# A change to a kernel

A Trainium2 kernel in raw Bass. Each change is traced through the code before it is run; then its result is given, and at the end why.

## The inputs

From the reference program:

~~~python
D_MODEL = 1024
BATCH = 1
SEQ = 512
DEPTH = 1
GRID_W = 64
N_MEM = 256
D_HYENA = 512
HYENA_GROUPS = 8
HYENA_ORDER = 2
SHORT_CONV = 3
FILTER_BANDS = 16
FILTER_EMB = 1 + 2 * FILTER_BANDS
FILTER_FF = 64
DECAY_TARGET = 1e-2
FAST_DECAY_PCT = 0.3
SLOW_DECAY_PCT = 1.5
N_Q_HEADS = 8
N_KV_HEADS = 2
HEAD_DIM = 64
D_ATTN = N_Q_HEADS * HEAD_DIM
D_KV = N_KV_HEADS * HEAD_DIM
Q_BLOCK = 128
ROPE_THETA = 10000.0
D_MIX = D_HYENA + D_ATTN
D_IN = (HYENA_ORDER + 1) * D_HYENA + D_ATTN + 2 * D_KV
MEM_HEADS = 4
MEM_HEAD_DIM = 128
D_MEM_ATTN = MEM_HEADS * MEM_HEAD_DIM
N_GROUPS = 4
EXPERTS_PER_GROUP = 4
N_EXPERTS = N_GROUPS * EXPERTS_PER_GROUP
TOP_K = 2
D_EXPERT = 512
EPS = 1e-6
kernel_name = 'hybrid_hyena_gqa_hmoe_encoder'
~~~

The reference program's inputs, by name, type and shape:

~~~text
x: float32 [1, 512, 1024]
mem: float32 [1, 256, 1024]
norm_mix: float32 [1, 1024]
w_in: float32 [1, 1024, 2304]
hyena_short_w: float32 [1, 3, 1536]
hyena_short_b: float32 [1, 1536]
filt_w1: float32 [1, 33, 64]
filt_b1: float32 [1, 64]
filt_w2: float32 [1, 64, 64]
filt_b2: float32 [1, 64]
filt_w3: float32 [1, 64, 2048]
filt_sin_freq: float32 [1, 2, 64]
hyena_skip: float32 [1, 2, 512]
attn_q_norm: float32 [1, 64]
attn_k_norm: float32 [1, 64]
out_norm_hyena: float32 [1, 512]
out_norm_attn: float32 [1, 512]
w_out: float32 [1, 1024, 1024]
norm_xattn: float32 [1, 1024]
norm_mem: float32 [1, 1024]
w_q_mem: float32 [1, 1024, 512]
w_k_mem: float32 [1, 1024, 512]
w_v_mem: float32 [1, 1024, 512]
mem_q_norm: float32 [1, 128]
mem_k_norm: float32 [1, 128]
w_o_mem: float32 [1, 512, 1024]
norm_moe: float32 [1, 1024]
w_router_grp: float32 [1, 1024, 4]
b_router_grp: float32 [1, 4]
w_router_exp: float32 [1, 1024, 16]
b_router_exp: float32 [1, 16]
w_gate: float32 [1, 16, 1024, 512]
w_up: float32 [1, 16, 1024, 512]
w_down: float32 [1, 16, 512, 1024]
~~~

## The kernel

This version passes the check below. Parts that the changes do not touch are left out, as marked.

~~~python
from contextlib import ExitStack
import numpy as np
import concourse.bass as bass
from concourse import mybir
F32 = mybir.dt.float32
F32R = mybir.dt.float32r
I32 = mybir.dt.int32
ALU = mybir.AluOpType
ACT = mybir.ActivationFunctionType
AX = mybir.AxisListType
P = 128
T, D = 512, 1024
TT, KT = T // P, D // P
# ... lines 14 to 17 left out
HALF = T // 2
NQ, NKV, HD = 8, 2, 64
MH, MHD = 4, 128
NG, EPG = 4, 4
NE = NG * EPG
FE = 512
FB, FF = 33, 64
EPS = 1e-6
NB = 28
MAXB = 24
SPARE = 2 * T
# ... lines 29 to 34 stand in the diff
COLS = {}
_at = 0
for _name, _n in (("norm_mix", KT), ("norm_xattn", KT), ("norm_mem", KT), ("norm_moe", KT),
                  ("short_w", 3 * 12), ("short_b", 12), ("skip", 2 * CT), ("hyena_norm", CT),
# ... lines 39 to 42 left out
ROWS = {}
_at = 0
for _name, _n in (("gq", HD), ("gk", HD), ("gmq", MHD), ("gmk", MHD), ("b_router", NG + NE),
                  ("first4", 4), ("expert", NE), ("extra", 8)):
# ... lines 47 to 90 left out
def build(nc, a, out, rec_dram, xn_dram, y_dram):
    with ExitStack() as ctx:
        base = nc.sbuf_base + (-nc.sbuf_base) % 64
        used = []
        def at(name, kb, shape, dt=F32):
            return nc.alloc_sbuf_tensor_at(name, shape, dt, offset=base + int(kb * KB))
# ... lines 97 to 119 left out
        dft = at("dft", 104, [P, 2, 4, HALF])
        idft = at("idft", 112, [P, 2, 4, HALF])
# ... lines 122 to 141 left out
        x2 = at("x2", 120, [P, TT, D])
        yT_hi = at("yT_hi", 136, [P, KT, T], F32R)
        yT_lo = at("yT_lo", 64, [P, KT, T], F32R)
# ... lines 145 to 150 left out
        xn = at("xn", 80, [P, TT, D])
        mq = at("mq", 152, [P, TT, 512])
        mqT = at("mqT", 160, [P, MH, T])
        mpT = at("mpT", 176, [P, MH, MT, T])
# ... lines 155 to 166 stand in the diff
        meta_i = at("meta_i", 185, [P, 2, 2], I32)
        meta_g = at("meta_g", 185.125, [P, 2, 1])
        gather_i = at("gather_i", 185.25, [P, 2, 1], I32)
        e_tab = at("e_tab", 185.5, [1, 32], I32)
        slot_i = at("slot_i", 186, [P, 2, TT], I32)
        wr = at("wr", 187, [P, KT, NG + NE])
        rec = at("rec", 188, [P, 2, TT, 4])
# ... lines 174 to 176 left out
        ident = at("ident", 201, [P, P])
        ones = at("ones", 201.5, [P, P])
        blk = at("blk", 202, [P, P])
        tri = at("tri", 202.5, [P, P])
        small = at("small", 203, [P, 400])
        banks = [ctx.enter_context(nc.psum_tensor(f"bank{b}", [P, 512], F32)) for b in range(8)]
        def sem(name):
            return ctx.enter_context(nc.semaphore(name))
        jobs = psum_jobs()
        number, place, uses = {}, {}, [0] * 8
        turn, first_s = 0, jobs.index(("S", 0))
        last_s = max(n for n, j in enumerate(jobs) if j[0] == "PT")
        for n, j in enumerate(jobs):
            if j[0] == "O":
                b = 6 + j[1] % 2
            else:
                number[j] = len(number)
                span = 6 if first_s <= n <= last_s else 8
                b, turn = turn % span, (turn + 1) % span
# ... lines 196 to 199 left out
        def bank(job):
            return banks[place[job][0]]
        def wait_filled(eng, job):
            eng.wait_ge(filled, number[job] + 1)
        def free(ins, job):
            ins.then_inc(freed[place[job][0]], 1)
        def wait_freed(eng, job):
            eng.wait_ge(freed[place[job][0]], place[job][1] + 1)
        def open_bank(pe, job):
            b, use = place[job]
# ... lines 210 to 216 stand in the diff
        ring_used = sem("ring_used")
        s_hi = sem("hi_ready")
        s_xn = sem("xn_ready")
        s_arg = sem("mlp_arg_ready")
# ... lines 221 to 256 left out
        s_r4 = sem("route_expert_exp")
        s_oh = sem("onehots_ready")
        s_slot = sem("slots_ready")
        s_scat = sem("records_scattered")
# ... lines 261 to 274 stand in the diff
        s_out = sem("stored")
        waited_pool, waited_sp = sem("waited_pool"), sem("waited_sp")
        def col(name, i=0, n=P):
            c = COLS[name] + i
            return cols[0:n, c:c + 1]
        def row(name):
            lo, hi = ROWS[name]
            return rows[:, lo:hi]
        w_in = a["w_in"][0].rearrange("(t p) n -> p t n", p=P)
# ... lines 284 to 303 left out
        def wait_used(eng, n):
# ... lines 305 to 307 left out
            else:
                eng.wait_ge(ring_used, sum(last_piece[p[0]] != m for m, p in enumerate(pieces[:n + 1])))
# ... lines 310 to 320 left out
        def _(sp_):
# ... lines 322 to 325 left out
            sp_.dma_start(cols[:], a["cols"]).then_inc(ld["cols"], 16)
            sp_.dma_start(zemb[:], a["zemb"]).then_inc(ld["zemb"], 16)
            sp_.dma_start(w1[:], a["filt_w1"][0]).then_inc(ld["w12"], 16)
            sp_.dma_start(w2[:], a["filt_w2"][0]).then_inc(ld["w12"], 16)
            x_src = a["x"][0].rearrange("(i p) d -> p i d", p=P)
            for n, m in enumerate((ident, ones, blk, tri)):
                sp_.dma_start(m[:], a["mats"][:, n, :]).then_inc(ld["mats"], 16)
            sp_.dma_start(mem_raw[:], a["mem"][0].rearrange("(j p) d -> p j d", p=P)).then_inc(ld["mem"], 16)
            for n in range(NSLOT):
                load_piece(n)
            for i in range(TT):
                sp_.dma_start(x_in[:, i, :], x_src[:, i, :]).then_inc(ld["x"], 16)
            sp_.dma_start(w3[:], a["filt_w3"][0]).then_inc(ld["w3"], 16)
            sp_.dma_start(decay[:], a["decay"]).then_inc(ld["decay"], 16)
            sp_.dma_start(dft[:], a["dft"]).then_inc(ld["dft"], 16)
            sp_.dma_start(rows[:], a["rows"]).then_inc(ld["rows"], 16)
            sp_.dma_start(rope[:], a["rope"]).then_inc(ld["rope"], 16)
            sp_.dma_start(idft[:], a["idft"]).then_inc(ld["idft"], 16)
            sp_.dma_start(rec_dram, a["rec_init"]).then_inc(ld["rec0"], 16)
            for n in range(NSLOT, len(pieces)):
                load_piece(n)
                if n == last_piece["kv"] + NSLOT:
                    wait_freed(sp_, ("inv", 1, CT - 1))
                    sp_.wait_ge(s_z, 2 * CT)
                    for i in range(TT):
                        sp_.dma_start(x2[:, i, :], x_src[:, i, :]).then_inc(ld["x2"], 16)
            views = [wg_v, wu_v, wd_v]
            def slot_view(s):
                return slot[s][:].rearrange("p (t n) -> p t n", t=(8, 8, 4)[s % 3])
            wait_freed(sp_, ("mk", MT - 1))
            wait_freed(sp_, ("mv", MT - 1))
# ... lines 357 to 362 stand in the diff
            sp_.wait_ge(s_store, 16 * TT)
            for s in range(3, 6):
                sp_.dma_start(slot_view(s), views[s - 3][:, 1]).then_inc(w_ld[s], 16)
            sp_.wait_ge(s_scat, 16 * 2 * TT)
# ... lines 367 to 382 stand in the diff
            for i in range(TT):
                for r in range(2):
                    sp_.dma_start(y_back[:, r, i, :], y_dram[r * T + i * P:r * T + (i + 1) * P, :])\
                        .then_inc(ld["back"], 16)
            for i in range(TT):
                sp_.wait_ge(s_fin, 2 * (i + 1))
                sp_.dma_start(out[0, i * P:(i + 1) * P, :], x2[:, i, :]).then_inc(s_out, 16)
            sp_.wait_ge(s_out, 16 * TT)
        @block.gpsimd
        def _(pool):
            steps = [0]
            def link(ins):
                steps[0] += 1
                ins.then_inc(pchain, 1)
                pool.wait_ge(pchain, steps[0])
            def filter_parts(o, t):
# ... lines 399 to 402 left out
                pool.tensor_tensor(sum_diff[o][:, 1, t, :], fwd, bwd, ALU.subtract).then_inc(s_spdm, 1)
            def spec_parts(o, f):
                pool.wait_ge(s_ke, 2 * o + f + 1)
                for c in range(2):
                    pool.tensor_tensor(spec[:, o, f, c, :], ep[:, c, :], ep[:, 2 + c, :], ALU.add)
                    last = pool.tensor_tensor(spec[:, o, f, 2 + c, :], ep[:, c, :], ep[:, 2 + c, :], ALU.subtract)
                last.then_inc(s_kab, 1)
# ... lines 410 to 433 left out
            for i in range(TT):
                pool.wait_ge(s_xn, TT + 3 + i + 1)
                pool.dma_start(xn_dram[i * P:(i + 1) * P, :], xn[:, i, :]).then_inc(s_store, 16)
            pool.wait_ge(ld["rec0"], 16)
            pool.wait_ge(s_slot, 1)
            for r in range(2):
                for i in range(TT):
                    pool.indirect_dma_start(rec_dram, bass.IndirectOffsetOnAxis(ap=slot_i[:, r, i:i + 1], axis=0),
                                            rec[:, r, i, :], None).then_inc(s_scat, 16)
            pool.wait_ge(ld["rec"], 16)
            pool.wait_ge(s_store, 16 * TT)
            pool.wait_ge(s_tab, 1)
# ... lines 446 to 452 stand in the diff
                    .then_inc(s_meta, 1)
            def gather(b, q):
                if not isinstance(b, int) or b >= 2:
                    pool.wait_ge(s_t, 2 * b - 2)
                pool.tensor_copy(gather_i[:, q, :], rec_sb[:, bass.ds(b, 1), 0:1].rearrange("p b c -> p (b c)"))\
                    .then_inc(s_gi, 1)
                pool.wait_ge(s_gi, b + 1)
                pool.sem_inc(waited_pool, 1)
                pool.indirect_dma_start(hg[q][:], None, xn_dram,
# ... lines 462 to 468 stand in the diff
                pool.sem_inc(waited_pool, 1)
                pool.indirect_dma_start(y_dram, bass.IndirectOffsetOnAxis(ap=meta_i[:, q, 0:1], axis=0),
                                        eo[q][:], None).then_inc(s_sc[q], 16)
            gather(0, 0)
# ... lines 473 to 478 left out
            nb = pool.value_load(e_tab[0:1, 31:32], min_val=0, max_val=MAXB - NE) + NE
            with pool.Fori(2, nb, 2) as b:
# ... lines 481 to 487 left out
            for q in range(2):
                pool.wait_ge(s_gath[q], (nb + 2) * 8)
        @block.scalar
        def _(act):
            steps = [0]
            def link(ins):
                steps[0] += 1
                ins.then_inc(achain, 1)
                act.wait_ge(achain, steps[0])
            def sine(j, dst):
                act.wait_ge(s_arg, j + 1)
                act.activation(dst[:], mlp_arg[:], ACT.Sin).then_inc(s_sin, 1)
            fb_flat = at("junk", 192, [P, D])[:]
            eps = small[:, 395:396]
            def rms(src, first, n, count):
                for i in range(n):
                    act.activation(fb_flat, src[:, i, :], ACT.Square, accum_out=small[:, first + i:first + i + 1])\
                        .then_inc(s_sq, 1)
                    act.wait_ge(s_sq, count - n + i + 1)
                act.activation(small[:, 16 + first:16 + first + n], small[:, first:first + n], ACT.Sqrt,
                               bias=eps, scale=1.0 / D).then_inc(s_rms, 1)
            act.wait_ge(ld["cols"], 16)
# ... lines 510 to 516 left out
            def head_rms(first, n, width, count):
                act.wait_ge(s_ms, count)
                act.activation(small[:, first:first + n], small[:, first:first + n], ACT.Sqrt, bias=eps,
                               scale=1.0 / width).then_inc(s_hrms, 1)
            def weight_hi(lo, n):
                for m in range(lo, lo + n):
# ... lines 523 to 525 left out
                    act.activation(w_hi[m % NSLOT][:], w_raw[m % NSLOT][:], ACT.Copy).then_inc(s_wh, 1)
            def split_hi(job, dst, scale=1.0):
                wait_filled(act, job)
                act.activation(dst, bank(job)[:], ACT.Copy, scale=scale).then_inc(s_hi, 1)
            def centre_tap(lo):
                for c in range(lo, lo + 4):
                    job = ("u", c)
                    wait_filled(act, job)
                    act.activation(u[:, c, :].rearrange("p (two m) -> p two m", two=2),
                                   bank(job)[:].rearrange("p (m two) -> p two m", two=2), ACT.Identity,
                                   bias=col("short_b", c), scale=col("short_w", 12 + c)).then_inc(s_conv, 1)
# ... lines 537 to 571 left out
            act.wait_ge(ld["x"], 16 * TT)
            rms(x_in, 4, TT, TT)
            act.wait_ge(ld["mem"], 16)
# ... lines 575 to 579 left out
            act.wait_ge(s_xn, TT + 1)
# ... lines 581 to 601 left out
            act.wait_ge(ld["rows"], 16)
            act.activation(row("gq"), row("gq"), ACT.Copy, scale=HD ** -0.5).then_inc(s_gq, 1)
# ... lines 604 to 652 left out
            def gqa_exp(s):
# ... lines 654 to 657 left out
                free(act.activation(pr[:, s % NPR, :], bank(("S", s))[:], ACT.Exp, bias=small[:, 100 + s:101 + s],
                                    scale=small[:, c0:c0 + 1],
# ... lines 660 to 677 left out
            def x_norm_squares(first, jobkey, count):
                for i in range(TT):
# ... lines 680 to 683 left out
                    act.wait_ge(s_sq, count + i + 1)
                    act.activation(small[:, 16 + first + i:17 + first + i], small[:, first + i:first + i + 1], ACT.Sqrt,
                                   bias=eps, scale=1.0 / D).then_inc(s_rms, 1)
# ... lines 687 to 691 left out
            act.wait_ge(s_xn, TT + 2)
# ... lines 693 to 699 left out
            def mem_exp(s):
# ... lines 701 to 704 left out
                for c in range(2):
                    ins = act.activation(pr[:, s % NPR, c * NM:(c + 1) * NM], bank(("MS", s))[:, c * NM:(c + 1) * NM], ACT.Exp,
                                         bias=small[:, 180 + 2 * s + c:181 + 2 * s + c],
                                         scale=small[:, 40 + MH * i + 2 * hp + c:41 + MH * i + 2 * hp + c],
                                         accum_out=small[:, 200 + 2 * s + c:201 + 2 * s + c])
                free(ins, ("MS", s))
            def mem_pt(s):
# ... lines 712 to 714 left out
                free(act.activation(mpT[:, 2 * hp:2 * hp + 2, :, i * P:(i + 1) * P],
                                    bank(job)[:].rearrange("p (h t n) -> p h t n", h=2, t=MT), ACT.Copy), job)
# ... lines 717 to 725 left out
            for k in range(0, KT, 2):
                wait_filled(act, ("hT", 2, k))
                free(act.activation(hT[:, k, :], bank(("hT", 2, k))[:], ACT.Copy, scale=col("norm_moe", k)), ("hT", 2, k))
            x_norm_squares(12, "wom", 10)
            act.wait_ge(s_r1, 1)
# ... lines 731 to 777 stand in the diff
            def link(ins):
                steps[0] += 1
                ins.then_inc(dchain, 1)
                dve.wait_ge(dchain, steps[0])
            def range_reduce(j):
# ... lines 783 to 786 left out
                link(dve.tensor_scalar(mlp_arg[:], bank(job)[0:FF, :], col("b1" if j == 0 else "b2", 0, FF),
                                       col("freq", j, FF), ALU.add, ALU.mult))
                link(dve.tensor_scalar(mlp_k[:], mlp_arg[:], 1.0 / (2 * np.pi), 12582912.0, ALU.mult, ALU.add))
                link(dve.tensor_scalar(mlp_k[:], mlp_k[:], 12582912.0, None, ALU.subtract))
                hi = 6.28125
                link(dve.scalar_tensor_tensor(mlp_arg[:], mlp_k[:], -hi, mlp_arg[:], ALU.mult, ALU.add))
                link(dve.scalar_tensor_tensor(mlp_arg[:], mlp_k[:], -(2 * np.pi - hi), mlp_arg[:], ALU.mult, ALU.add))
                dve.tensor_scalar(mlp_arg[:], mlp_arg[:], float(np.float32(-3.1415925)), float(np.float32(3.1415925)),
                                  ALU.max, ALU.min).then_inc(s_arg, 1)
            dve.wait_ge(ld["cols"], 16)
            def weight_lo(lo, n):
                for m in range(lo, lo + n):
                    dve.wait_ge(s_wh, m + 1)
                    slot_ = m % NSLOT
# ... lines 801 to 820 left out
            for i in range(TT):
                dve.tensor_scalar(x_in[:, i, :], x_in[:, i, :], small[:, 20 + i:21 + i], None, ALU.mult).then_inc(s_xn, 1)
            dve.wait_ge(s_rms, 2)
            dve.reciprocal(small[:, 16:18], small[:, 16:18]).then_inc(s_xn, 1)
# ... lines 825 to 830 left out
            dve.wait_ge(ld["decay"], 16)
            def filters(o, t):
# ... lines 833 to 836 left out
                if o == 0 and t == 1:
                    dve.wait_ge(s_hi, KT // 2)
# ... lines 839 to 923 left out
            def pointwise(o, f):
# ... lines 925 to 932 left out
                dve.tensor_tensor(ab[:, 3, :], ep[:, 1, :], ep[:, 3, :], ALU.subtract).then_inc(s_b, 1)
# ... lines 934 to 950 left out
                dve.tensor_tensor(s_[:, 3, :], ep[:, 2, :], ab[:, 1, :], ALU.subtract).then_inc(s_ab, 1)
# ... lines 952 to 987 left out
            dve.wait_ge(ld["rows"], 16)
            dve.wait_ge(ld["rope"], 16)
# ... lines 990 to 1047 left out
            def hyena_norm(c):
# ... lines 1049 to 1052 left out
                def pairs(ap):
# ... lines 1054 to 1104 left out
            dve.wait_ge(ld["x2"], 16 * TT)
# ... lines 1106 to 1115 left out
            dve.reciprocal(small[:, 24:28], small[:, 24:28]).then_inc(s_xn, 1)
# ... lines 1117 to 1155 left out
            for k in range(1, KT, 2):
                job = ("hT", 2, k)
                wait_filled(dve, job)
                free(dve.tensor_scalar(hT[:, k, :], bank(job)[:], col("norm_moe", k), None, ALU.mult), job)
            def R(lo, n):
                return rt[:, lo:lo + n]
            def R3(lo, w, n=TT):
                return rt[:, lo:lo + n * w].rearrange("p (t w) -> p t w", w=w)
            def bc(x, w):
                return x.unsqueeze(2).to_broadcast([P, TT, w])
# ... lines 1166 to 1173 stand in the diff
            for i in range(TT):
                ins = dve.scalar_tensor_tensor(lg[:, i, :], bank(job)[:, i * 20:(i + 1) * 20], small[:, 28 + i:29 + i],
                                               row("b_router"), ALU.mult, ALU.add)
            free(ins, job)
            wait_freed(dve, job)
            gl = lg[:, :, 0:NG]
            link(dve.tensor_reduce(R(80, 4), gl, AX.X, ALU.max))
            dve.tensor_tensor(R3(84, 4), gl, bc(R(80, 4), 4), ALU.subtract).then_inc(s_r1, 1)
            first4 = row("first4").unsqueeze(1).to_broadcast([P, TT, 4])
            def first_only(dst, x, top, scratch, scratch1):
                link(dve.tensor_tensor(dst, x, bc(top, 4), ALU.is_equal))
                link(dve.tensor_tensor(scratch, dst, first4, ALU.mult))
                link(dve.tensor_reduce(scratch1, scratch, AX.X, ALU.max))
                link(dve.tensor_tensor(dst, scratch, bc(scratch1, 4), ALU.is_equal))
            ohg = R3(120, 4)
            first_only(ohg, gl, R(80, 4), R3(136, 4), R(152, 4))
# ... lines 1190 to 1202 left out
            dve.tensor_tensor(R(200, 4), R(180, 4), R(176, 4), ALU.subtract).then_inc(s_r3, 1)
            first_only(oh2, rest, R(180, 4), R3(136, 4), R(152, 4))
            dve.wait_ge(s_r2, 1)
            link(dve.tensor_reduce(R(260, 4), R3(100, 4), AX.X, ALU.add))
            link(dve.reciprocal(R(260, 4), R(260, 4)))
            dve.wait_ge(s_r4, 1)
            link(dve.tensor_scalar(R(264, 4), R(204, 4), 1.0, None, ALU.add))
            link(dve.reciprocal(R(264, 4), R(264, 4)))
            link(dve.tensor_tensor(R(268, 4), R(260, 4), R(264, 4), ALU.mult))
            link(dve.tensor_tensor(R(272, 4), R(268, 4), R(204, 4), ALU.mult))
            E1 = rt[:, 300:364].rearrange("p (t g e) -> p t g e", t=TT, g=NG)
            E2 = rt[:, 364:428].rearrange("p (t g e) -> p t g e", t=TT, g=NG)
            for oh, E in ((oh1, E1), (oh2, E2)):
                for t in range(TT):
                    ins = dve.tensor_tensor(E[:, t], ohg[:, t, :].unsqueeze(2).to_broadcast([P, NG, EPG]),
                                            oh[:, t, :].unsqueeze(1).to_broadcast([P, NG, EPG]), ALU.mult)
            link(ins)
# ... lines 1220 to 1228 stand in the diff
                    link(dve.scalar_tensor_tensor(dst, x, float(v), dst, op, ALU.add))
            ov, inc, nxt = R(720, 16), R(736, 16), R(752, 16)
            above(ov, cnt, (128, 256, 384), ALU.is_gt, None)
            link(dve.tensor_copy(inc, ov))
            for s in (1, 2, 4, 8):
                dve.tensor_copy(nxt[:, 0:s], inc[:, 0:s])
                link(dve.tensor_tensor(nxt[:, s:], inc[:, s:], inc[:, 0:NE - s], ALU.add))
                inc, nxt = nxt, inc
            hi = R(780, 64)
            above(hi, pos, (128, 256, 384), ALU.is_ge, None)
            far, lo, blkn = R(850, 64), R(920, 64), R(990, 64)
            link(dve.scalar_tensor_tensor(lo, hi, -128.0, pos, ALU.mult, ALU.add))
            link(dve.tensor_scalar(far, hi, 0.0, None, ALU.is_gt))
            exp4 = row("expert").unsqueeze(1).to_broadcast([P, TT, NE])
            link(dve.tensor_tensor(R(1060, 16), inc, ov, ALU.subtract))
            link(dve.tensor_tensor(R(1060, 16), R(1060, 16), row("expert"), ALU.subtract))
# ... lines 1245 to 1256 left out
            for r in range(2):
                dve.tensor_copy(rec[:, r, :, 0], tok)
                dve.tensor_scalar(rec[:, r, :, 1], tok, float(r * T), None, ALU.add)
                dve.tensor_copy(rec[:, r, :, 3], tok)
                ins = dve.tensor_copy(rec[:, r, :, 2], R(268 + 4 * r, 4))
            ins.then_inc(s_slot, 1)
            tab = rt[0:1, 1300:1332]
            tot = inc[0:1, 15:16]
            cmp = rt[0:1, 1340:1468].rearrange("p (i e) -> p i e", e=NE)
            link(dve.tensor_tensor(cmp, inc[0:1, :].unsqueeze(1).to_broadcast([1, 8, NE]),
                                   rows[0:1, ROWS["extra"][0]:ROWS["extra"][1]].unsqueeze(2).to_broadcast([1, 8, NE]), ALU.is_le))
            link(dve.memset(tab, 0.0))
            dve.tensor_copy(tab[:, 0:NE], rows[0:1, ROWS["expert"][0]:ROWS["expert"][1]])
            link(dve.tensor_reduce(tab[:, NE:NE + 8], cmp, AX.X, ALU.add))
            link(dve.tensor_scalar(tab[:, NE:NE + 8], tab[:, NE:NE + 8], float(NE - 1), None, ALU.min))
            half = rt[0:1, 1480:1481]
# ... lines 1273 to 1311 stand in the diff
                dve.wait_ge(s_fin, 2 * i + 1)
                dve.tensor_tensor(x2[:, i, :], x2[:, i, :], y_back[:, 1, i, :], ALU.add).then_inc(s_fin, 1)
        @block.tensor
        def _(pe):
            def done(ins):
                ins.then_inc(filled, 1)
            def accumulate(job, dst, pairs):
                for n, (l, r) in enumerate(pairs):
                    ins = pe.matmul(dst, l, r, start=(n == 0), stop=(n == len(pairs) - 1))
                return ins
            def transposes(job, srcs, width=P):
                open_bank(pe, job)
                for n, s in enumerate(srcs):
                    ins = pe.transpose(bank(job)[:, n * width:(n + 1) * width], s, ident[:])
                done(ins)
            def mlp(j):
                job = ("mlp", j)
                open_bank(pe, job)
                if j == 0:
                    pe.wait_ge(ld["w12"], 32)
                    pe.wait_ge(ld["zemb"], 16)
# ... lines 1333 to 1340 left out
            def residual_done(key):
                def ready(k):
                    if k % (KT // 2) == 0:
                        for i in range(TT):
                            wait_freed(pe, (key, 2 * k // KT, i))
                return ready
            def chunk_jobs(name, act_hi, act_lo, weights_first=False, width=512, part=slice(None)):
                for n in range(first_piece[name], last_piece[name] + 1)[part]:
# ... lines 1349 to 1351 left out
                    for j, job in enumerate(jobs_):
                        if k0 == 0:
                            open_bank(pe, job)
                        tile_ = slice(j * P, (j + 1) * P)
# ... lines 1356 to 1400 left out
            pe.wait_ge(ld["mats"], 64)
            pe.wait_ge(ld["mem"], 16)
# ... lines 1403 to 1408 left out
            hT_jobs(0, x_in, lambda k: pe.wait_ge(s_xn, TT))
            pe.wait_ge(s_sin, 2)
            pe.wait_ge(ld["w3"], 16)
# ... lines 1412 to 1414 left out
            pe.wait_ge(ld["dft"], 16)
# ... lines 1416 to 1438 left out
            def inv_jobs(o):
                pe.wait_ge(s_ab, 2 * o + 2)
                if o == 0:
                    pe.wait_ge(ld["idft"], 16)
# ... lines 1443 to 1472 left out
            def score(s):
# ... lines 1474 to 1481 left out
                lo = HD * (h % 2)
# ... lines 1483 to 1548 left out
            for h in range(MH):
                job = ("mo", h)
                open_bank(pe, job)
                done(accumulate(job, bank(job)[:], [(mv[:, k, h * MHD:(h + 1) * MHD], mpT[:, h, k, :]) for k in range(MT)]))
# ... lines 1553 to 1556 left out
            hT_jobs(2, x2, residual_done("wom"))
            for k in range(KT):
# ... lines 1559 to 1561 left out
            pe.wait_ge(ld["wr"], 16)
            for i in range(TT):
                ins = accumulate(job, bank(job)[:, i * 20:(i + 1) * 20],
                                 [(hT[:, k, i * P:(i + 1) * P], wr[:, k, :]) for k in range(KT)])
            done(ins)
# ... lines 1567 to 1638 stand in the diff
    freq = (half + 0.5) * 2.0 * np.pi / (2 * T)
    parity = np.concatenate([t[0::2], t[1::2]])
    ang = parity[:, None] * freq[None, :]
    cs, sn = np.cos(ang), -np.sin(ang)
    dft = np.zeros((P, 2, 4, HALF))
    for par in range(2):
        for k in range(2):
            r = par * HALF + k * P
            dft[:, k, 2 * par] = cs[r:r + P]
            dft[:, k, 2 * par + 1] = sn[r:r + P]
    idft = np.zeros((P, 2, 4, HALF))
    for f in range(2):
        for par in range(2):
            r = slice(par * HALF, (par + 1) * HALF)
            idft[:, f, 2 * par] = cs[r, f * P:(f + 1) * P].T / T
# ... lines 1654 to 1666 left out
        for s, pos in enumerate((tok // 64, tok % 64)):
# ... lines 1668 to 1677 left out
    rec = np.zeros((P, NB, 4))
# ... lines 1679 to 1681 left out
_DIRECT = ["x", "mem", "w_in", "filt_w1", "filt_w2", "filt_w3", "w_out", "w_q_mem", "w_k_mem", "w_v_mem", "w_o_mem",
           "w_gate", "w_up", "w_down"]
def kernel(**inputs):
# ... lines 1685 to 1687 left out
    arrays = {k: v[k] for k in _DIRECT}
    arrays.update(_constants())
# ... lines 1690 to 1694 left out
    not_first = np.ones((P, 1), np.float32)
    not_first[0] = 0.0
    token = (np.arange(P)[:, None] + P * np.arange(TT)[None, :]).astype(np.float32)
    arrays["cols"] = np.ascontiguousarray(np.concatenate(
        [column(v[k]) for k in ("norm_mix", "norm_xattn", "norm_mem", "norm_moe", "hyena_short_w", "hyena_short_b",
                                "hyena_skip", "out_norm_hyena", "out_norm_attn", "filt_b1", "filt_b2")]
        + [column(v["filt_sin_freq"][0, j]) for j in range(2)]
        + [column(v["mem_q_norm"]), not_first, token], axis=1))
    one_row = np.concatenate([v["attn_q_norm"][0], v["attn_k_norm"][0], v["mem_q_norm"][0], v["mem_k_norm"][0],
# ... lines 1704 to 1709 stand in the diff
    nc = _bacc.Bacc("TRN2", target_bir_lowering=False, num_devices=1)
    aps = {k: nc.dram_tensor(f"in_{k}", x.shape, mybir.dt.from_np(x.dtype), kind="ExternalInput").ap()
           for k, x in arrays.items()}
    out = nc.dram_tensor("out_0_dram", (1, T, D), F32, kind="ExternalOutput").ap()
    rec_dram = nc.dram_tensor("rec_dram", (P * NB, 4), F32, kind="Internal").ap()
    xn_dram = nc.dram_tensor("xn_dram", (T, D), F32, kind="Internal").ap()
    y_dram = nc.dram_tensor("y_dram", (2 * T + P, D), F32, kind="Internal").ap()
    build(nc, aps, out, rec_dram, xn_dram, y_dram)
    r = _run(nc, [{f"in_{k}": x for k, x in arrays.items()}], core_ids=[0])
    return r.results[0]["out_0_dram"]
~~~

## The check

Each version is built for the chip and then run in the instruction-level simulator with its race detector on. The run must end, and the outputs must be finite and agree with the reference within bounds. A version can fail by a data race, a semaphore race, a deadlock, NaN or inf, wrong values, a read of memory that it has not written, or a refusal by the build. The simulator fills memory that was never written with NaN and refuses most reads of bytes that still belong to an earlier tile.

## Change 1, to the kernel above

~~~diff
--- before.py
+++ after.py
@@ -29,6 +29,8 @@
 AHEAD = 4
 MAHEAD = 3
 HN_STEP = 6
+NHI = 6
+PIECES = 12
 NSLOT = 3
 NPR = 4
 KB = 1024
@@ -155,12 +157,17 @@
         moT_hi = at("moT_hi", 104, [P, MH, T], F32R)
         moT_lo = at("moT_lo", 112, [P, MH, T], F32R)
         slot = [at(f"slot{s}", 16 * s, [P, 4096]) for s in range(6)]
+        e_hi = [at(f"e_hi{j}", 96 + 4 * j, [P, 1024], F32R) for j in range(NHI)]
+        e_lo = [at(f"e_lo{s}", 16 * s, [P, 4096], F32R) for s in range(6)]
         hg = [at(f"hg{q}", 136 + 4 * q, [P, D]) for q in range(2)]
-        hgT = [at(f"hgT{q}", 144 + 4 * q, [P, KT, P]) for q in range(2)]
-        sg = [at(f"sg{q}", 152 + 2 * q, [P, FE]) for q in range(2)]
-        ga = [at(f"ga{q}", 156 + 2 * q, [P, FE]) for q in range(2)]
-        gaT = [at(f"gaT{q}", 160 + 2 * q, [P, 4, P]) for q in range(2)]
-        eo = [at(f"eo{q}", 164 + 4 * q, [P, D]) for q in range(2)]
+        hgT_hi = at("hgT_hi", 144, [P, KT * P], F32R)
+        hgT_lo = at("hgT_lo", 148, [P, KT * P], F32R)
+        sg = at("sg", 152, [P, FE])
+        ga = at("ga", 154, [P, FE])
+        gaT_hi = at("gaT_hi", 156, [P, FE], F32R)
+        gaT_lo = at("gaT_lo", 158, [P, FE], F32R)
+        eo = [at(f"eo{q}", 160 + 4 * q, [P, D]) for q in range(2)]
+        g_moe = at("g_moe", 168, [P, D])
         y_back = at("y_back", 0, [P, 2, TT, D])
         rt = at("rt", 172, [P, 3072])
         rec_sb = at("rec_sb", 184, [P, NB, 4])
@@ -210,7 +217,7 @@
             if use:
                 pe.wait_ge(freed[b], use)
         ld = {k: sem(f"ld_{k}") for k in ("x", "mem", "cols", "rows", "rope", "mats", "w12", "w3", "zemb", "decay",
-                                          "dft", "idft", "x2", "wr", "rec0", "rec", "back")}
+                                          "dft", "idft", "x2", "g_moe", "wr", "rec0", "rec", "back")}
         ring_ld = [sem(f"ring_ld{s}") for s in range(NSLOT)]
         s_wh = sem("weight_hi_ready")
         s_wl = sem("weight_lo_ready")
@@ -261,14 +268,17 @@
         s_tab = sem("tables_ready")
         dchain, achain, pchain = sem("dve_step"), sem("act_step"), sem("pool_step")
         w_ld = [sem(f"expert_w_ld{s}") for s in range(6)]
-        s_gate, s_up, s_down0, s_down = sem("gate_done"), sem("up_done"), sem("down0_done"), sem("down_done")
+        s_ehi = sem("expert_hi_ready")
+        s_elo = sem("expert_lo_ready")
+        s_used = sem("expert_piece_used")
         s_gath = [sem(f"gathered{q}") for q in range(2)]
         s_gi = sem("gather_index_ready")
         s_t = sem("rows_transposed")
-        s_ta, s_td = sem("rowsT_evac_act"), sem("rowsT_evac_dve")
+        s_rhi, s_rlo = sem("rowsT_hi_ready"), sem("rowsT_lo_ready")
         s_silu, s_mul = sem("silu_done"), sem("act_mul_done")
-        s_at, s_ate = sem("actT_filled"), sem("actT_evac")
-        s_oa, s_od = sem("out_evac_act"), sem("out_evac_dve")
+        s_at = sem("actT_filled")
+        s_ahi, s_alo = sem("actT_hi_ready"), sem("actT_lo_ready")
+        s_oa = sem("out_evac")
         s_meta = sem("meta_ready")
         s_sc = [sem(f"rows_scattered{q}") for q in range(2)]
         s_fin = sem("sum_ready")
@@ -357,6 +367,7 @@
             wait_freed(sp_, ("mo", MH - 1))
             wait_used(sp_, len(pieces) - 1)
             sp_.dma_start(wr[:], a["w_router"]).then_inc(ld["wr"], 16)
+            sp_.dma_start(g_moe[:], a["g_moe"]).then_inc(ld["g_moe"], 16)
             for s in range(3):
                 sp_.dma_start(slot_view(s), views[s][:, 0]).then_inc(w_ld[s], 16)
             wait_freed(sp_, ("router",))
@@ -367,16 +378,22 @@
             sp_.dma_start(rec_sb[:], rec_dram.rearrange("(p b) c -> p b c", p=P)).then_inc(ld["rec"], 16)
             sp_.wait_ge(s_tab, 1)
             nb = sp_.value_load(e_tab[0:1, 31:32], min_val=0, max_val=MAXB - NE) + NE
-            with sp_.Fori(2, nb, 2) as b:
+            def expert_load(b, q, c):
+                e = sp_.value_load(e_tab[0:1, bass.ds(b, 1)], min_val=0, max_val=NE - 1)
+                sp_.wait_ge(s_used, PIECES * (b - 2) + (4, 8, 24)[c])
+                sp_.sem_inc(waited_sp, 1)
+                s = 3 * q + c
+                sp_.dma_start(slot_view(s), views[c][:, bass.ds(e, 1)].rearrange("p e t n -> p (e t) n"))\
+                    .then_inc(w_ld[s], 16)
+            for b, q, c in ((2, 0, 0), (2, 0, 1), (3, 1, 0), (3, 1, 1), (2, 0, 2)):
+                expert_load(b, q, c)
+            with sp_.Fori(4, nb, 2) as b:
                 for q in range(2):
-                    e = sp_.value_load(e_tab[0:1, bass.ds(b + q, 1)], min_val=0, max_val=NE - 1)
-                    for c, used_by in enumerate((s_gate, s_up, s_down)):
-                        sp_.wait_ge(used_by, b + q - 1)
-                        sp_.sem_inc(waited_sp, 1)
-                        s = 3 * q + c
-                        sp_.dma_start(slot_view(s), views[c][:, bass.ds(e, 1)].rearrange("p e t n -> p (e t) n"))\
-                            .then_inc(w_ld[s], 16)
-            sp_.wait_ge(s_down, nb)
+                    expert_load(b + q, q, 0)
+                    expert_load(b + q, q, 1)
+                    expert_load(b + q - 1, 1 - q, 2)
+            expert_load(nb - 1, 1, 2)
+            sp_.wait_ge(s_used, nb * PIECES + 4)
             sp_.sem_inc(waited_sp, 1)
             for q in range(2):
                 sp_.wait_ge(s_sc[q], nb * 8)
@@ -446,7 +463,6 @@
             def meta(b, q):
                 if not isinstance(b, int) or b >= 2:
                     pool.wait_ge(s_oa, b - 1)
-                    pool.wait_ge(s_od, b - 1)
                     pool.wait_ge(s_sc[q], (b - q) * 8)
                 pool.tensor_copy(meta_i[:, q, 0:1], rec_sb[:, bass.ds(b, 1), 1:2].rearrange("p b c -> p (b c)"))
                 pool.tensor_copy(meta_g[:, q, :], rec_sb[:, bass.ds(b, 1), 2:3].rearrange("p b c -> p (b c)"))\
@@ -462,7 +478,6 @@
                                         bass.IndirectOffsetOnAxis(ap=gather_i[:, q, :], axis=0)).then_inc(s_gath[q], 16)
             def scatter(b, q):
                 pool.wait_ge(s_oa, b + 1)
-                pool.wait_ge(s_od, b + 1)
                 pool.wait_ge(s_meta, b + 1)
                 if not isinstance(b, int) or b >= 1:
                     pool.wait_ge(s_sc[1 - q], (b + q) * 8)
@@ -731,47 +746,62 @@
             act.activation(rt[:, 100:116], rt[:, 84:100], ACT.Exp).then_inc(s_r2, 1)
             act.wait_ge(s_r3, 1)
             act.activation(rt[:, 204:208], rt[:, 200:204], ACT.Exp).then_inc(s_r4, 1)
-            def rows_evac(b, q):
-                act.wait_ge(s_t, 2 * b + 1)
+            def hi_part(b, slot_, part, j):
+                if not isinstance(b, int) or PIECES * b + j >= NHI:
+                    act.wait_ge(s_used, PIECES * b + j - NHI + 1)
+                act.activation(e_hi[j % NHI][:], slot[slot_][:, 1024 * part:1024 * (part + 1)], ACT.Copy).then_inc(s_ehi, 1)
+            def hi_parts(b, q, lo, hi):
+                for j in range(lo, hi):
+                    kind, part = j // 4, j % 4
+                    slot_ = 3 * q + kind if kind < 2 else 3 * (1 - q) + 2
+                    act.wait_ge(w_ld[slot_], (b - q) * 8 + 16 if kind < 2 else (b + q) * 8)
+                    hi_part(b, slot_, part, j)
+            def rows_hi(b):
+                act.wait_ge(s_t, 2 * b + 2)
+                for half in range(2):
+                    ins = act.activation(hgT_hi[:, 512 * half:512 * (half + 1)], banks[half][:], ACT.Copy)
+                ins.then_inc(s_rhi, 1)
+            def silu(b):
+                act.wait_ge(s_used, PIECES * b + 4)
+                if not isinstance(b, int) or b >= 1:
+                    act.wait_ge(s_mul, b)
+                act.activation(sg[:], banks[2][:], ACT.Silu).then_inc(s_silu, 1)
+            def actT_hi(b):
+                act.wait_ge(s_at, b + 1)
+                act.activation(gaT_hi[:], banks[4][:], ACT.Copy).then_inc(s_ahi, 1)
+            def out_evac(b, q, used):
+                act.wait_ge(s_used, used)
+                act.wait_ge(s_meta, b + 1)
+                act.activation(eo[q][:, 0:512], banks[5][:], ACT.Copy, scale=meta_g[:, q, :])
+                act.activation(eo[q][:, 512:D], banks[6][:], ACT.Copy, scale=meta_g[:, q, :]).then_inc(s_oa, 1)
+            def turn(b, q):
+                hi_parts(b, q, 0, 4)
                 if not isinstance(b, int) or b >= 2:
-                    act.wait_ge(s_up, b - 1)
-                for k in range(4):
-                    ins = act.activation(hgT[q][:, k, :], banks[0][:, k * P:(k + 1) * P], ACT.Copy, scale=col("norm_moe", k))
-                ins.then_inc(s_ta, 1)
-            def silu(b, q):
-                act.wait_ge(s_gate, b + 1)
-                if not isinstance(b, int) or b >= 2:
-                    act.wait_ge(s_mul, b - 1)
-                act.activation(sg[q][:], banks[2][:], ACT.Silu).then_inc(s_silu, 1)
-            def actT_evac(b, q):
-                act.wait_ge(s_at, b + 1)
-                if not isinstance(b, int) or b >= 2:
-                    act.wait_ge(s_down, b - 1)
-                act.activation(gaT[q][:].rearrange("p k n -> p (k n)"), banks[4][:], ACT.Copy).then_inc(s_ate, 1)
-            def out_evac(b, q):
-                act.wait_ge(s_down0, b + 1)
-                act.wait_ge(s_meta, b + 1)
-                act.activation(eo[q][:, 0:512], banks[5][:], ACT.Copy, scale=meta_g[:, q, :]).then_inc(s_oa, 1)
-            rows_evac(0, 0)
-            silu(0, 0)
-            rows_evac(1, 1)
-            actT_evac(0, 0)
-            silu(1, 1)
-            rows_evac(2, 0)
-            out_evac(0, 0)
-            actT_evac(1, 1)
+                    out_evac(b - 2, q, PIECES * b)
+                if not isinstance(b, int) or b >= 1:
+                    actT_hi(b - 1)
+                first = isinstance(b, int) and b == 0
+                hi_parts(b, q, 4, 8 if first else 9)
+                silu(b)
+                if first:
+                    act.sem_inc(s_ehi, 4)
+                else:
+                    hi_parts(b, q, 9, PIECES)
+                rows_hi(b + 1)
+            rows_hi(0)
+            turn(0, 0)
+            turn(1, 1)
             act.wait_ge(s_tab, 1)
             nb = act.value_load(e_tab[0:1, 31:32], min_val=0, max_val=MAXB - NE) + NE
             with act.Fori(2, nb, 2) as b:
-                silu(b, 0)
-                rows_evac(b + 1, 1)
-                out_evac(b - 1, 1)
-                actT_evac(b, 0)
-                silu(b + 1, 1)
-                rows_evac(b + 2, 0)
-                out_evac(b, 0)
-                actT_evac(b + 1, 1)
-            out_evac(nb - 1, 1)
+                turn(b, 0)
+                turn(b + 1, 1)
+            out_evac(nb - 2, 0, PIECES * nb)
+            actT_hi(nb - 1)
+            act.wait_ge(w_ld[5], nb * 8)
+            for j in range(4):
+                hi_part(nb, 5, j, j)
+            out_evac(nb - 1, 1, PIECES * nb + 4)
         @block.vector
         def _(dve):
             steps = [0]
@@ -1166,8 +1196,10 @@
             dve.wait_ge(s_rms, 2 + 2 * TT)
             dve.reciprocal(small[:, 28:32], small[:, 28:32]).then_inc(s_xn, 1)
             dve.wait_ge(s_xn, TT + 3)
+            dve.wait_ge(ld["g_moe"], 16)
             for i in range(TT):
-                dve.tensor_scalar(xn[:, i, :], x2[:, i, :], small[:, 28 + i:29 + i], None, ALU.mult).then_inc(s_xn, 1)
+                dve.scalar_tensor_tensor(xn[:, i, :], x2[:, i, :], small[:, 28 + i:29 + i], g_moe[:], ALU.mult, ALU.mult)\
+                    .then_inc(s_xn, 1)
             lg = R3(0, NG + NE)
             job = ("router",)
             wait_filled(dve, job)
@@ -1220,9 +1252,17 @@
             dve.tensor_tensor(R(428, 64), R(300, 64), R(364, 64), ALU.add).then_inc(s_oh, 1)
             job = ("count",)
             wait_filled(dve, job)
-            free(dve.tensor_copy(R(500, 80), bank(job)[:, 0:80]), job)
+            free(dve.tensor_copy(rt[:, 1500:1628], bank(job)[:, 0:128]), job)
             wait_freed(dve, job)
-            pos, cnt = R(500, 64), R(564, 16)
+            within, whole = rt[:, 1500:1564], rt[:, 1564:1628]
+            ends = R(516, 64)
+            link(dve.tensor_copy(ends[:, 0:NE], whole[:, 0:NE]))
+            for i in range(1, TT):
+                link(dve.tensor_tensor(ends[:, NE * i:NE * (i + 1)], ends[:, NE * (i - 1):NE * i],
+                                       whole[:, NE * i:NE * (i + 1)], ALU.add))
+            pos, cnt = R(1640, 64), R(564, 16)
+            dve.tensor_copy(pos[:, 0:NE], within[:, 0:NE])
+            link(dve.tensor_tensor(pos[:, NE:], within[:, NE:], ends[:, 0:3 * NE], ALU.add))
             def above(dst, x, bounds, op, scratch):
                 link(dve.tensor_scalar(dst, x, float(bounds[0]), None, op))
                 for v in bounds[1:]:
@@ -1273,39 +1313,52 @@
             above(half, tot, (1, 3, 5, 7), ALU.is_ge, None)
             link(dve.tensor_scalar(tab[:, 31:32], half, 2.0, None, ALU.mult))
             dve.tensor_copy(e_tab[:], tab).then_inc(s_tab, 1)
-            def rows_evac(b, q):
-                dve.wait_ge(s_t, 2 * b + 2)
-                if not isinstance(b, int) or b >= 2:
-                    dve.wait_ge(s_up, b - 1)
-                for k in range(4, 8):
-                    ins = dve.tensor_scalar(hgT[q][:, k, :], banks[1][:, (k - 4) * P:(k - 3) * P], col("norm_moe", k), None, ALU.mult)
-                ins.then_inc(s_td, 1)
-            def act_mul(b, q):
+            def lo_part(b, slot_, part, j):
+                dve.wait_ge(s_ehi, PIECES * b + j + 1)
+                at_ = slice(1024 * part, 1024 * (part + 1))
+                dve.tensor_tensor(e_lo[slot_][:, at_], slot[slot_][:, at_], e_hi[j % NHI][:].bitcast(F32), ALU.subtract)\
+                    .then_inc(s_elo, 1)
+            def lo_parts(b, q, lo, hi):
+                for j in range(lo, hi):
+                    kind = j // 4
+                    lo_part(b, 3 * q + kind if kind < 2 else 3 * (1 - q) + 2, j % 4, j)
+            def rows_lo(b):
+                dve.wait_ge(s_rhi, b + 1)
+                for half in range(2):
+                    at_ = slice(512 * half, 512 * (half + 1))
+                    ins = dve.tensor_tensor(hgT_lo[:, at_], banks[half][:], hgT_hi[:, at_].bitcast(F32), ALU.subtract)
+                ins.then_inc(s_rlo, 1)
+            def act_mul(b):
                 dve.wait_ge(s_silu, b + 1)
-                dve.wait_ge(s_up, b + 1)
-                if not isinstance(b, int) or b >= 2:
-                    dve.wait_ge(s_at, b - 1)
-                dve.tensor_tensor(ga[q][:], sg[q][:], banks[3][:], ALU.mult).then_inc(s_mul, 1)
-            def out_evac(b, q):
-                dve.wait_ge(s_down, b + 1)
-                dve.wait_ge(s_meta, b + 1)
-                dve.tensor_scalar(eo[q][:, 512:D], banks[6][:], meta_g[:, q, :], None, ALU.mult).then_inc(s_od, 1)
+                dve.wait_ge(s_used, PIECES * b + 8)
+                if not isinstance(b, int) or b >= 1:
+                    dve.wait_ge(s_at, b)
+                dve.tensor_tensor(ga[:], sg[:], banks[3][:], ALU.mult).then_inc(s_mul, 1)
+            def actT_lo(b):
+                dve.wait_ge(s_ahi, b + 1)
+                dve.tensor_tensor(gaT_lo[:], banks[4][:], gaT_hi[:].bitcast(F32), ALU.subtract).then_inc(s_alo, 1)
+            def turn(b, q):
+                lo_parts(b, q, 0, 4)
+                if not isinstance(b, int) or b >= 1:
+                    actT_lo(b - 1)
+                if isinstance(b, int) and b == 0:
+                    lo_parts(b, q, 4, 8)
+                    dve.sem_inc(s_elo, 4)
+                else:
+                    lo_parts(b, q, 4, PIECES)
+                act_mul(b)
+                rows_lo(b + 1)
             dve.wait_ge(s_tab, 1)
-            rows_evac(0, 0)
-            act_mul(0, 0)
-            rows_evac(1, 1)
-            act_mul(1, 1)
-            rows_evac(2, 0)
-            out_evac(0, 0)
+            rows_lo(0)
+            turn(0, 0)
+            turn(1, 1)
             nb = dve.value_load(e_tab[0:1, 31:32], min_val=0, max_val=MAXB - NE) + NE
             with dve.Fori(2, nb, 2) as b:
-                act_mul(b, 0)
-                rows_evac(b + 1, 1)
-                out_evac(b - 1, 1)
-                act_mul(b + 1, 1)
-                rows_evac(b + 2, 0)
-                out_evac(b, 0)
-            out_evac(nb - 1, 1)
+                turn(b, 0)
+                turn(b + 1, 1)
+            actT_lo(nb - 1)
+            for j in range(4):
+                lo_part(nb, 5, j, j)
             dve.wait_ge(ld["back"], 16 * 2 * TT)
             for i in range(TT):
                 dve.tensor_tensor(x2[:, i, :], x2[:, i, :], y_back[:, 0, i, :], ALU.add).then_inc(s_fin, 1)
@@ -1567,72 +1620,74 @@
             job = ("count",)
             open_bank(pe, job)
             pe.wait_ge(s_oh, 1)
-            for i in range(TT + 1):
-                pairs = [(ones[:], rt[:, 428 + NE * j:428 + NE * (j + 1)]) for j in range(i)]
-                if i < TT:
-                    pairs += [(tri[:], rt[:, 428 + NE * i:428 + NE * (i + 1)])]
-                ins = accumulate(job, bank(job)[:, i * NE:(i + 1) * NE], pairs)
-            done(ins)
+            pe.matmul(bank(job)[:, 0:64], tri[:], rt[:, 428:492], start=True, stop=True)
+            done(pe.matmul(bank(job)[:, 64:128], ones[:], rt[:, 428:492], start=True, stop=True))
             for b in range(7):
                 pe.wait_ge(freed[b], uses[b])
             pe.wait_ge(s_tab, 1)
-            def view(s):
-                return slot[s][:].rearrange("p (t n) -> p t n", t=(8, 8, 4)[s % 3])
             def rows_T(b, q):
                 pe.wait_ge(s_gath[q], (b - q) * 8 + 16)
                 if not isinstance(b, int) or b >= 1:
-                    pe.wait_ge(s_ta, b)
-                    pe.wait_ge(s_td, b)
+                    pe.wait_ge(s_rlo, b)
                 for half in range(2):
                     for k in range(4):
                         c = 4 * half + k
                         ins = pe.transpose(banks[half][:, k * P:(k + 1) * P], hg[q][:, c * P:(c + 1) * P], ident[:])
                     ins.then_inc(s_t, 1)
+            def three(dst, act_hi, act_lo, w_hi_, w_lo_, first, last):
+                pe.matmul(dst, act_hi, w_hi_, start=first, stop=False)
+                pe.matmul(dst, act_hi, w_lo_, start=False, stop=False)
+                return pe.matmul(dst, act_lo, w_hi_, start=False, stop=last)
             def gate_up(b, q):
-                pe.wait_ge(s_ta, b + 1)
-                pe.wait_ge(s_td, b + 1)
+                pe.wait_ge(s_rlo, b + 1)
                 if not isinstance(b, int) or b >= 1:
                     pe.wait_ge(s_mul, b)
-                for c, sem_ in ((0, s_gate), (1, s_up)):
-                    pe.wait_ge(w_ld[3 * q + c], (b - q) * 8 + 16)
-                    w = view(3 * q + c)
-                    accumulate(None, banks[2 + c][:], [(hgT[q][:, k, :], w[:, k, :]) for k in range(KT)]).then_inc(sem_, 1)
-            def acts_T(b, q):
+                for j in range(8):
+                    kind, part = j // 4, j % 4
+                    pe.wait_ge(s_elo, PIECES * b + j + 1)
+                    for kk in range(2):
+                        k = 2 * part + kk
+                        tile_, cols_ = slice(k * P, (k + 1) * P), slice(kk * 512, (kk + 1) * 512)
+                        lo_ = slice(k * 512, (k + 1) * 512)
+                        ins = three(banks[2 + kind][:], hgT_hi[:, tile_], hgT_lo[:, tile_], e_hi[j % NHI][:, cols_],
+                                    e_lo[3 * q + kind][:, lo_], k == 0, k == KT - 1)
+                    ins.then_inc(s_used, 1)
+            def acts_T(b):
                 pe.wait_ge(s_mul, b + 1)
                 if not isinstance(b, int) or b >= 1:
-                    pe.wait_ge(s_ate, b)
+                    pe.wait_ge(s_alo, b)
                 for k in range(4):
-                    ins = pe.transpose(banks[4][:, k * P:(k + 1) * P], ga[q][:, k * P:(k + 1) * P], ident[:])
+                    ins = pe.transpose(banks[4][:, k * P:(k + 1) * P], ga[:, k * P:(k + 1) * P], ident[:])
                 ins.then_inc(s_at, 1)
-            def down(b, q):
-                pe.wait_ge(s_ate, b + 1)
-                pe.wait_ge(w_ld[3 * q + 2], (b - q) * 8 + 16)
+            def down(b, q, turn_, j0):
+                pe.wait_ge(s_alo, b + 1)
                 if not isinstance(b, int) or b >= 1:
                     pe.wait_ge(s_oa, b)
-                    pe.wait_ge(s_od, b)
-                w = view(3 * q + 2)
-                for half, sem_ in ((0, s_down0), (1, s_down)):
-                    accumulate(None, banks[5 + half][:], [(gaT[q][:, k, :], w[:, k, half * 512:(half + 1) * 512])
-                                                          for k in range(4)]).then_inc(sem_, 1)
+                for k in range(4):
+                    pe.wait_ge(s_elo, PIECES * turn_ + j0 + k + 1)
+                    tile_ = slice(k * P, (k + 1) * P)
+                    for half in range(2):
+                        cols_ = slice(half * 512, (half + 1) * 512)
+                        lo_ = slice(k * D + half * 512, k * D + (half + 1) * 512)
+                        ins = three(banks[5 + half][:], gaT_hi[:, tile_], gaT_lo[:, tile_], e_hi[(j0 + k) % NHI][:, cols_],
+                                    e_lo[3 * q + 2][:, lo_], k == 0, k == 3)
+                    ins.then_inc(s_used, 1)
+            def turn(b, q):
+                gate_up(b, q)
+                rows_T(b + 1, 1 - q)
+                if isinstance(b, int) and b == 0:
+                    pe.sem_inc(s_used, 4)
+                else:
+                    down(b - 1, 1 - q, b, 8)
+                acts_T(b)
             rows_T(0, 0)
-            gate_up(0, 0)
-            rows_T(1, 1)
-            acts_T(0, 0)
-            gate_up(1, 1)
-            rows_T(2, 0)
-            down(0, 0)
-            acts_T(1, 1)
+            turn(0, 0)
+            turn(1, 1)
             nb = pe.value_load(e_tab[0:1, 31:32], min_val=0, max_val=MAXB - NE) + NE
             with pe.Fori(2, nb, 2) as b:
-                gate_up(b, 0)
-                rows_T(b + 1, 1)
-                down(b - 1, 1)
-                acts_T(b, 0)
-                gate_up(b + 1, 1)
-                rows_T(b + 2, 0)
-                down(b, 0)
-                acts_T(b + 1, 1)
-            down(nb - 1, 1)
+                turn(b, 0)
+                turn(b + 1, 1)
+            down(nb - 1, 1, nb, 0)
 def _constants():
     t = np.arange(T)
     half = np.arange(HALF)
@@ -1704,6 +1759,7 @@
                               v["b_router_grp"][0], v["b_router_exp"][0],
                               np.array([4, 3, 2, 1], np.float32), np.arange(NE, dtype=np.float32),
                               np.arange(8, dtype=np.float32)])
+    arrays["g_moe"] = np.ascontiguousarray(np.broadcast_to(v["norm_moe"][0], (P, D)))
     arrays["rows"] = np.ascontiguousarray(np.broadcast_to(one_row, (P, one_row.size)))
     arrays["w_router"] = np.ascontiguousarray(
         np.concatenate([v["w_router_grp"][0], v["w_router_exp"][0]], axis=1).reshape(KT, P, NG + NE).transpose(1, 0, 2))
~~~

### Trace

1. The diff, hunk by hunk.
 - `NHI = 6`, `PIECES = 12`.
 - Buffers: `e_hi` at 96 to 120 KiB, `e_lo` aliasing `slot` at 0 to 96, single `hgT_hi/lo`, `sg`, `ga`, `gaT_hi/lo` at 144 to 160, `eo` at 160 to 168, `g_moe` at 168 to 172.
 - Semaphores: `s_ehi`, `s_elo`, `s_used`, `s_rhi/s_rlo`, `s_ahi/s_alo`, one `s_oa`; the old gate, up, down and `s_od` go.
 - SP: `g_moe` load and new `expert_load`. Pool: the `s_od` waits go.
 - ACT, DVE, PE: a new `turn` per block over banks 0 to 6, with `sem_inc(…, 4)` in block 0.
 - Router count: two matmuls of 64 columns, then DVE prefix sums in `rt`. Host: `arrays["g_moe"]`.

2. Space. `e_hi` ends at 96+24=120, where `x2` begins. `eo` ends at 168, `g_moe` at 172, where `rt` (12 KiB) begins and ends at 184. `e_hi` covers `moT_hi/lo`, which wom reads. ACT writes `e_hi` only after `rows_hi(0)` waits `s_t` of 2, and PE issues that after the router. `g_moe` lands after the freed waits on `mo`. What earlier lay at 168 is in left-out lines.

3. Are the counts right? `within` is columns 0:64 and `whole` 64:128, both written before `done`. `ends` at 516 accumulates four groups, so its last group is 516+48=564, which is `cnt`. `pos` gets `within` plus `ends[0:48]` from the second group on. The links stand between dependent steps. Two `start=True` matmuls in one bank clear bits, not data, and neither accumulates afterwards. This closes.

4. Does `g_moe` have a writer before its reader? SP loads it with 16 and DVE waits `ld["g_moe"]` 16 before forming `xn`. Each `xn` write still increments `s_xn` once, so Pool's `TT + 3 + i + 1` holds.

5. SP loads. Thresholds in order are 4, 8, 16, 20, 24, then for b=4: 28, 32, 36 (down of 3), 40, 44, 48. They rise, and each equals the last use of the block two earlier: down of b-2 finishes in turn b-1 at 12b. `w_ld` for gate at b=2 is 32. For the down piece in turn 1 (q=1), slot 2, it is (1+1)*8=16; in the tail, slot 5 needs nb*8. All agree with 16 per load.

6. Layout. A gate part of 1024 columns holds two k tiles of 512, and `lo_` starts at `k * 512`. A down part holds one k tile of 1024, and `lo_` uses `k * D`. The `e_hi` index restarts at 0 each turn, since 12 is a multiple of 6. F32R operands match on both sides.

7. Single buffers. Could `rows_hi(b+1)` overwrite `hgT_hi` under `gate_up(b)`? It waits `s_t` of 2b+4, the transposes issued after `gate_up(b)`; the Trainium skill's TensorE page says matmuls complete in program order. `gaT_hi` is covered likewise through `s_at`, bank 4 through `s_alo`, banks 5 and 6 through `s_oa`, `sg` through `s_mul`.

8. Does anything wait in a ring? In turn b ACT does hi 0..3, `out_evac(b-2)`, `actT_hi(b-1)`, hi 4..8, silu, hi 9..11, `rows_hi(b+1)`. Hi 11 needs `s_used` 12b+6, which up pieces supply. `out_evac(b-2)` needs 12b, the end of turn b-1. The tail runs pieces 12nb to 12nb+3 on all three engines, and SP waits `nb * PIECES + 4`. No cycle shows; Pool's loop order is left out.

9. The filler increments of block 0. After pieces 0 to 3 the DVE runs `lo_parts(b, q, 4, 8)` and directly `dve.sem_inc(s_elo, 4)`. The pieces use `.then_inc(s_elo, 1)`, which fires on completion. Is the bare `sem_inc` held until they complete? The Trainium skill's PSUM page says semaphore ops are sequencer-only instructions, and that the sequencer waits for earlier instructions to be dispatched, not completed.

10. Numbers for `s_elo`. DVE passes the wait `s_ehi` of 8, dispatches piece 7 (1024 fp32 elements), and meets `sem_inc`. With piece 7 still running, `s_elo` is at most 7; the filler makes it 11. PE's wait for piece 7 is `pe.wait_ge(s_elo, PIECES * b + j + 1)`, that is 8. It passes at 11, although `e_lo[1]` columns 3072 to 4095 are not finished. So one wait can be met by different increments. Nothing between piece 7 and the filler on the DVE waits for `s_elo`.

11. The kernel's own `link` helper waits on a semaphore even between two DVE instructions, so the earlier one's completion is not left to queue order there. The filler has no such wait.

12. The same on PE. `pe.sem_inc(s_used, 4)` follows `gate_up(0)` and `rows_T(1, 1)`. PE passes `s_elo` of 8, and ACT's piece 7 wanted only `s_used` of 2. So at the filler `s_used` may be as low as 2, making 6. `silu(0)` waits 4 and SP's first reload of slot 0 waits 4; both could pass with gate pieces 2 and 3 in flight. `act_mul(0)` and the slot 1 load wait 8, which pieces plus filler can also reach early.

13. On ACT `act.sem_inc(s_ehi, 4)` follows silu, whose wait on `s_used` of 4 does not cover hi piece 7. DVE's wait of 8 can be met by 7+4 or fewer. Later turns are ordered: turn 1 on ACT starts after `s_t` of 4, behind all of `gate_up(0)`, and from turn 1 on only piece completions increment these semaphores.

14. Weighing. Addresses, layouts, load counts and steady-state turns close. The open place is the three bare fillers in block 0, and the `s_elo` one is the tightest, because the filler stands right behind the last completion increment that PE awaits. The ambiguity is in the semaphore first, with the early read of `e_lo` as its consequence. The doubt is whether the detector orders a bare increment behind earlier instructions of its engine. A semaphore race is the expected first report.

Verdict before the run: it fails with a semaphore race (chance of passing: 31 in 100).

### Result

The version failed with a semaphore race.

~~~text
SemaphoreRace: DVE (I-3095) increments semaphore 187:expert_lo_ready from 8 to 12 and is not ordered after PE (I-5528)'s wait for it >= 3, which can be met by DVE (I-3084) (incremented it to 3) and also by this update: on hardware the wait may pass after either.
~~~

## Trying a fix

Steps 9 and 10 found this: the message's increment of `expert_lo_ready` from 8 to 12 is `dve.sem_inc(s_elo, 4)`, and PE's wait for 3 is that of piece 2. Steps 12 and 13 name the same slip for `s_used` and `s_ehi`. Each filler needs a wait for its own eight completions.

~~~diff
--- before.py
+++ after.py
@@ -785,4 +785,5 @@
                 silu(b)
                 if first:
+                    act.wait_ge(s_ehi, 8)
                     act.sem_inc(s_ehi, 4)
                 else:
@@ -1344,4 +1345,5 @@
                 if isinstance(b, int) and b == 0:
                     lo_parts(b, q, 4, 8)
+                    dve.wait_ge(s_elo, 8)
                     dve.sem_inc(s_elo, 4)
                 else:
@@ -1677,4 +1679,5 @@
                 rows_T(b + 1, 1 - q)
                 if isinstance(b, int) and b == 0:
+                    pe.wait_ge(s_used, 8)
                     pe.sem_inc(s_used, 4)
                 else:
~~~

Each wait is for eight increments that the same engine has already issued, so it adds no ring. It orders the filler after every increment that the waits for 1 to 8 count. Totals stay at 12 for block 0, and waits for 9 to 12 count the filler, which precedes turn 1 on its engine. The remaining risk is a second fault in the later turns or in Pool's left-out order; the printed counts close, so passing is likely. Chance of passing: 82 in 100.

The patched version passed the check.

The pass confirms that an awaited own completion before each filler removes the reported race. No run tested the ACT or PE hunk alone, and the patched version was not run on a chip. This cures the fault and keeps the change. Each of the three engines now waits in block 0 until its eight pieces complete. On the DVE the filler could instead follow `act_mul(b)`, whose wait for `s_used` of 8 covers PE's waits, given the PE repair; no run tried this.

## Why change 1 failed

An increment that a `wait_ge` did not count is safe when ordered after the wait, or after the increments that the wait counted; this is settled from the tools' source. The bare filler had neither order. Before the change, the expert counts such as `s_gate` and `s_up` rose only by `.then_inc`, without fillers.

A chip could be harmed (not run): by the Trainium skill's PSUM page a semaphore op waits only for dispatch of earlier work.

The trace in hindsight. Steps 9 to 11 decided it, and they hold. Step 10 worked the case through piece 7, while the report took an earlier wait of PE. PE may still lag in the patched version, and that version passes, so lag alone is no race once the engine's own completions are awaited. Steps 12 and 13 named the sister fillers on `s_used` and `s_ehi`; the printed message names neither. The runs bear on step 14's doubt: the detector does not take the bare increment as ordered behind the completions of earlier DVE work, since it reported the filler without the wait and passed it with one. Step 2 (memory at 168) and step 8 (Pool's loop) rested on left-out lines.

To carry over. Where an increment, such as a bare `sem_inc` that pads a count, raises a semaphore that others wait on, take each `wait_ge` that does not count it. Check that the increment is ordered after that wait, or after the increments that the wait counts. A wait by the engine for its own completions gives the second order.
